# A change to a kernel

A Trainium2 kernel in Tile for eight cores. Each change is traced through the code before it is run; then its result is given, and at the end why.

## The inputs

From the reference program:

~~~python
D_MODEL = 1024
BATCH = 1
SEQ = 256
DEPTH = 2
CHUNK = 64
N_EVEN = (DEPTH + 1) // 2
N_ODD = DEPTH // 2
EPS = 1e-6
ADA_SCALE = 0.5
MIX_WIDTH = D_MODEL
POOL_WIDTH = MIX_WIDTH // 2
POOL_WINDOWS = (2, 4, 8, 16)
N_POOL = len(POOL_WINDOWS)
POOL_GROUP = POOL_WIDTH // N_POOL
S5_WIDTH = MIX_WIDTH - POOL_WIDTH
S5_GROUP = 16
S5_GROUPS = S5_WIDTH // S5_GROUP
S5_STATE = 64
S5_DT_MIN = 1e-3
S5_DT_MAX = 1e-1
M2_INNER = 2 * D_MODEL
M2_HEADDIM = 64
M2_HEADS = M2_INNER // M2_HEADDIM
M2_GROUPS = 8
M2_HPG = M2_HEADS // M2_GROUPS
M2_STATE = 128
M2_CONV = 4
M2_BC = M2_GROUPS * M2_STATE
M2_CONV_DIM = M2_INNER + 2 * M2_BC
M2_PROJ = M2_INNER + M2_CONV_DIM + M2_HEADS
M2_DT_MIN = 1e-3
M2_DT_MAX = 1e-1
FFN_HIDDEN = 2816
N_EXPERTS = 8
TOP_K = 2
EXPERT_HIDDEN = 3584
kernel_name = "hybrid_pool_s5_ssd_moe_streaming_trunk"
~~~

The reference program's inputs, by name, type and shape, before any split over the cores:

~~~text
x: bfloat16 [1, 256, 1024]
c: bfloat16 [1, 1024]
ada_w: bfloat16 [2, 1024, 6144]
ada_b: bfloat16 [2, 6144]
norm_g: bfloat16 [2, 4, 1024]
mix_w_in: bfloat16 [1, 1024, 1024]
pool_w: bfloat16 [1, 4, 128, 128]
pool_scale: bfloat16 [1, 512]
s5_lam_re: bfloat16 [1, 32, 64]
s5_lam_im: bfloat16 [1, 32, 64]
s5_log_step: bfloat16 [1, 32]
s5_b_re: bfloat16 [1, 32, 64, 16]
s5_b_im: bfloat16 [1, 32, 64, 16]
s5_c_re: bfloat16 [1, 32, 16, 64]
s5_c_im: bfloat16 [1, 32, 16, 64]
s5_d: bfloat16 [1, 512]
s5_w_glu: bfloat16 [1, 512, 512]
mix_w_out: bfloat16 [1, 1024, 1024]
ffn_w_gate: bfloat16 [1, 1024, 2816]
ffn_w_up: bfloat16 [1, 1024, 2816]
ffn_w_down: bfloat16 [1, 2816, 1024]
m2_w_in: bfloat16 [1, 1024, 6176]
m2_conv_w: bfloat16 [1, 4, 4096]
m2_conv_b: bfloat16 [1, 4096]
m2_dt_bias: bfloat16 [1, 32]
m2_a_log: bfloat16 [1, 32]
m2_d: bfloat16 [1, 32]
m2_norm_g: bfloat16 [1, 2048]
m2_w_out: bfloat16 [1, 2048, 1024]
moe_w_router: bfloat16 [1, 1024, 8]
moe_b_router: bfloat16 [1, 8]
moe_w_gate: bfloat16 [1, 8, 1024, 3584]
moe_w_up: bfloat16 [1, 8, 1024, 3584]
moe_w_down: bfloat16 [1, 8, 3584, 1024]
~~~

## The kernel

This version passes the check below. Parts that the changes do not touch are left out, as marked.

~~~python
import contextlib
import math
import ml_dtypes
import numpy as np
import concourse.bass as bass
from concourse import mybir
from concourse.kernels.custom_comms.mesh import (
    tile_mesh_allgather_device,
    tile_mesh_alltoall_device,
)
F32 = mybir.dt.float32
BF16 = mybir.dt.bfloat16
I32 = mybir.dt.int32
U32 = mybir.dt.uint32
AF = mybir.ActivationFunctionType
OP = mybir.AluOpType
AX = mybir.AxisListType
PSUM = bass.MemoryType.PSUM
RG = [list(range(8))]
P = 128
T = 256
D = 1024
ND = 8
EPS = 1e-6
CAP = 128
MAGIC = 12582912.0
def input_shard_spec():
    A = ("core_a", "core_b", "hbm")
# ... lines 29 to 85 left out
def kernel(tc, ins, outs):
# ... lines 87 to 89 left out
    V, S, G, PE, Q = nc.vector, nc.scalar, nc.gpsimd, nc.tensor, nc.sync
# ... lines 91 to 98 left out
    with (
        tc.tile_pool(name="const", bufs=1) as cp,
        tc.tile_pool(name="slots", bufs=17) as sp,
        tc.tile_pool(name="big", bufs=4) as bp,
        tc.tile_pool(name="psum", bufs=8, space=PSUM) as pp,
        contextlib.ExitStack() as stack,
        contextlib.ExitStack() as stack_m,
    ):
        uid = [0]
        def nm(s):
            uid[0] += 1
            return f"{s}_{uid[0]}"
        def ps(shape, dt=F32):
            n = nm("ps")
            return pp.tile(shape, dt, name=n, tag="ps")
        def slot(shape, dt=BF16):
            n = nm("slot")
            return sp.tile(shape, dt, name=n, tag="slot")
        def big(shape, dt=BF16):
            n = nm("big")
            return bp.tile(shape, dt, name=n, tag="big")
        cur = [None]
        def phase(name):
            stack.close()
            cur[0] = stack.enter_context(tc.tile_pool(name=name, bufs=1))
        def keep(shape, dt, name):
            return cp.tile(shape, dt, name=name, tag=name)
        def cst(shape, dt, name):
            return cur[0].tile(shape, dt, name=name, tag=name)
        def wk(shape, dt, tag, bufs=2):
            return cur[0].tile(shape, dt, name=nm(tag), tag=tag, bufs=bufs)
        def uk(shape, dt, tag, bufs=1):
            return cp.tile(shape, dt, name=nm(tag), tag=tag, bufs=bufs)
        phase("ph0")
        evac_i = [0]
        act_last = [None]
        def evac(out, in_):
            evac_i[0] += 1
            if evac_i[0] % 2:
                return V.tensor_copy(out=out, in_=in_)
            act_last[0] = S.copy(out=out, in_=in_)
            return act_last[0]
        def in_order(inst, before):
            tc.add_manual_dep(
                inst.ins,
                before.ins.name,
                mybir.DependencyInfo(mybir.DependencyClass.NoSync, mybir.DependencyReason.DATA),
                reason="engine_order",
            )
        def table(func, before):
            t = S.preload_act_table(func)
            in_order(t, before)
            return t
        todo = []
        def later(nbytes, fn):
            todo.append((nbytes, fn))
        def gated(inst, gate):
            if gate is not None:
                tc.add_manual_dep(
                    inst.ins,
                    gate.ins.name,
                    mybir.DependencyInfo(mybir.DependencyClass.Sync, mybir.DependencyReason.DATA),
                    reason="load_gate",
                )
        def release(gate, budget):
            left = budget * 1e6
            while todo and left > 0:
                n, fn = todo.pop(0)
                left -= n
                gated(fn(), gate)
# ... lines 169 to 173 left out
        S.dma_start(out=ca[:], in_=ca_d[:, :])
        S.dma_start(out=lam[:, 0, :], in_=ins["s5_lam_re"][0].rearrange("(k g) p -> k (g p)", k=2))
        S.dma_start(out=lam[:, 1, :], in_=ins["s5_lam_im"][0].rearrange("(k g) p -> k (g p)", k=2))
# ... lines 177 to 184 left out
        ident, iota, trow = ca[:, 0:128], ca[:, 128:256], ca[:, 128:384]
# ... lines 186 to 226 left out
        ustrict, causal = cb[:, 0:128], cb[:, 128:256]
        w_r = keep([P, ND, 8], BF16, "w_r")
        soon(lambda: G.dma_start(out=w_r[:], in_=ins["moe_w_router"][0].rearrange("(d p) e -> p d e", p=P)))
        b_r = keep([P, 8], BF16, "b_r")
        soon(lambda: G.dma_start(out=b_r[:], in_=ins["moe_b_router"][0:1, :].to_broadcast([P, 8])))
        eid = keep([P, 1], F32, "eid")
# ... lines 233 to 240 left out
        for hf in range(2):
# ... lines 242 to 251 left out
        for wt, key in ((w_fg, "ffn_w_gate"), (w_fu, "ffn_w_up")):
# ... lines 253 to 258 left out
        for i, wt in enumerate((ada_a1, ada_b1)):
            later(7.5e5, lambda i=i, wt=wt: Q.dma_start(out=wt[:], in_=ins["ada_w"][1, :, i * 3072 : (i + 1) * 3072]))
        wm = ins["m2_w_in"][0].rearrange("(d p) c -> p d c", p=P)
        w_ma = slot([P, ND, 512])
        w_mb = slot([P, ND, 264])
        for wt, o, off, mul, n in ((w_mb, 256, 6144, 4, 4), (w_ma, 256, 2048, 256, 256), (w_mb, 0, 4096, 128, 128), (w_mb, 128, 5120, 128, 128), (w_ma, 0, 0, 256, 256)):
            later(n * 2048, lambda wt=wt, o=o, off=off, mul=mul, n=n: Q.dma_start(out=wt[:, :, o : o + n], in_=wm[:, :, bass.ds(pid * mul + off, n)]))
        w_mo = slot([P, 2, D])
# ... lines 267 to 271 left out
        def expert_loads(put, store):
            for q in range(7):
                for key, v in (("g", wg_v), ("u", wu_v)):
                    def go(hf, key=key, v=v, q=q):
                        if hf == 0:
                            store[key].append(slot([P, ND, 512]))
                        return Q.dma_start(out=store[key][q][:, hf * 4 : hf * 4 + 4, :], in_=v[:, hf * 4 : hf * 4 + 4, q * 512 : (q + 1) * 512])
                    put(5e5, lambda go=go: go(0))
                    put(5e5, lambda go=go: go(1))
            for q in range(7):
                def god(hf, q=q):
                    if hf == 0:
                        store["d"].append(slot([P, 4, D]))
                    return Q.dma_start(out=store["d"][q][:, hf * 2 : hf * 2 + 2, :], in_=wd_v[:, q * 4 + hf * 2 : q * 4 + hf * 2 + 2, :])
# ... lines 286 to 310 left out
        def warm(n):
            o = ps([P, 512])
            for _ in range(n):
                PE.matmul(o[:, 0:384], lhsT=ident, rhs=ca[:, 0:384], start=True, stop=True)
        def transpose(out, in_, idn):
            PE.transpose(out, in_, idn)
# ... lines 317 to 319 left out
        def mod_mul(blocks):
            mp = ps([P, 512])
            for j, w in enumerate(blocks):
                PE.matmul(mp[:, j : j + 1], lhsT=w, rhs=cT[:], start=True, stop=True)
            return mp
        def mod_send(tag, mp, n):
            mine = keep([P, n], F32, "mm" + tag)
            g = V.tensor_copy(out=mine[:], in_=mp[:, 0:n])
            every = keep([P, 8, n], F32, "me" + tag)
            gates.append(g)
            tile_mesh_allgather_device(tc, every[:], mine[:], "R p f -> S p R f", replica_groups=RG)
            return every
        def blocks_of(t, n):
            return [t[:, j * 128 : (j + 1) * 128] for j in range(n)]
        def mod_recv(every, l, lo, n):
            m = mod[l][:, lo : lo + n]
            V.tensor_reduce(out=m, in_=every[:].rearrange("p r f -> p f r"), op=OP.add, axis=AX.X)
            V.tensor_add(out=m, in0=m, in1=adab[:, l, lo : lo + n])
        def norm_scale(l, i):
            V.scalar_tensor_tensor(out=gain[l][:, 2 * i, :], in0=mod[l][:, 8 + 24 * i : 16 + 24 * i], scalar=1.0, in1=ng[:, l, 2 * i, :], op0=OP.add, op1=OP.mult)
        def branch_gate(l, i):
            V.tensor_mul(out=gain[l][:, 2 * i + 1, :], in0=mod[l][:, 16 + 24 * i : 24 + 24 * i], in1=ng[:, l, 2 * i + 1, :])
        manual = tc.manual_schedule(engines={mybir.EngineType.DVE, mybir.EngineType.Activation, mybir.EngineType.PE, mybir.EngineType.Pool})
        stack_m.enter_context(manual)
        MUL, ADD, SUB = OP.mult, OP.add, OP.subtract
        TWO_PI = 6.283185
# ... lines 346 to 353 left out
        V.tensor_scalar(out=cth[:, 1:2], in0=cth[:, 0:1], scalar1=0.5, scalar2=0.5, op0=MUL, op1=ADD)
        V.tensor_mul(out=cT[:], in0=cth[:, 1:2], in1=cps[:, 0:1])
# ... lines 356 to 362 left out
        V.tensor_scalar(out=lr, in0=lp_[:, 0:2], scalar1=-1e-4, scalar2=None, op0=OP.min)
        V.tensor_copy(out=li, in_=lp_[:, 2:4])
        V.scalar_tensor_tensor(out=xn[:, 1, :], in0=x_tok[:, 1, :], scalar=1.0, in1=x_tok[:, 1, :], op0=MUL, op1=MUL, accum_out=ss[:, 1:2])
        mine_a = keep([P, 16], F32, "mma")
        V.tensor_copy(out=mine_a[:], in_=mpa[:, 0:16])
# ... lines 368 to 375 left out
        def interleave(*gens):
            live = list(gens)
            while live:
                for g in list(live):
                    try:
                        next(g)
                    except StopIteration:
                        live.remove(g)
        def newton(box):
            yield from rsqrt_steps(ss[:], [P, 2], 1.0 / D, "rs0", box)
# ... lines 386 to 407 left out
        S.activation(sn, phi, AF.Sin, scale=TWO_PI)
        S.activation(cs_, aph, AF.Sin, scale=-TWO_PI, bias=epsc[:, 1:2])
# ... lines 410 to 418 left out
        V.tensor_copy(out=par[:], in_=pt[:, 0:164])
# ... lines 420 to 434 left out
        def bk(ap):
            return ap.unsqueeze(2).to_broadcast([P, 2, 16])
        def table_steps():
            for k in range(2):
                V.tensor_scalar(out=ang[:, k * T : (k + 1) * T], in0=trow, scalar1=phi[:, k : k + 1], scalar2=None, op0=MUL)
                yield
            V.tensor_scalar(out=rnd, in0=ang, scalar1=MAGIC, scalar2=MAGIC, op0=ADD, op1=SUB)
            yield
            V.tensor_sub(out=ang, in0=ang, in1=rnd)
            S.activation(sinT, ang, AF.Sin, scale=TWO_PI)
            yield
            V.scalar_tensor_tensor(out=aab, in0=ang, scalar=-1.0, in1=ang, op0=MUL, op1=OP.max)
            S.activation(cosT, aab, AF.Sin, scale=-TWO_PI, bias=epsc[:, 1:2])
            yield
        def factor_steps():
# ... lines 450 to 475 left out
            for ri in range(2):
                for k in range(2):
                    V.tensor_tensor(
                        out=bbd[:, 2 * ri + k, :].rearrange("p (g h) -> p g h", g=4),
                        in0=bb[:, 4 + ri, k, :].unsqueeze(1).to_broadcast([P, 4, 16]),
                        in1=bmask[:, k, :].unsqueeze(2).to_broadcast([P, 4, 16]),
                        op=MUL,
                    )
            yield
        h0T = big([P, ND, T])
        def h0_steps():
            mod_recv(ev_a, 0, 0, 16)
# ... lines 488 to 490 left out
            for q in range(2):
                for dd in range(4):
                    d = 4 * q + dd
                    if q:
                        S.activation(h0T[:, d, :], hpzs[q][:, dd, :], AF.Identity, bias=m0[:, d : d + 1], scale=g0[:, 0, d : d + 1])
                    else:
                        V.tensor_scalar(out=h0T[:, d, :], in0=hpzs[q][:, dd, :], scalar1=g0[:, 0, d : d + 1], scalar2=m0[:, d : d + 1], op0=MUL, op1=ADD)
                        yield
        m0, g0 = mod[0], gain[0]
        tb_, fs_, hs_ = table_steps(), factor_steps(), h0_steps()
        for _ in range(2):
# ... lines 502 to 507 left out
        for i in range(2):
            for k in range(2):
                V.tensor_tensor(
                    out=cbd[:, i, k, :].rearrange("c (g p) -> c g p", g=2),
                    in0=sc[:, i, :].unsqueeze(1).to_broadcast([64, 2, 64]),
                    in1=cmask[:, k, :].unsqueeze(2).to_broadcast([64, 2, 64]),
                    op=MUL,
                )
# ... lines 516 to 520 left out
        for i in range(4):
            transpose(btp[:, i * 128 : (i + 1) * 128], bbd[:, i, :], ident)
        next(tb_)
        bT = cst([64, 4, P], BF16, "bT")
        V.tensor_copy(out=bT[:].rearrange("p a b -> p (a b)"), in_=btp[:])
        u5b = cst([64, T], BF16, "u5b")
        V.tensor_copy(out=u5b[:], in_=up[:, 0:T])
        u5s = cst([64, T], F32, "u5s")
        S.copy(out=u5s[:], in_=up[:, 0:T])
        bu = slot([P, 2, 512])
        for ri in range(2):
            b_ = ps([P, 512])
            for k in range(2):
                PE.matmul(b_[:, k * T : (k + 1) * T], lhsT=bT[:, 2 * ri + k, :], rhs=u5b[:], start=True, stop=True)
            (S.copy if ri else V.tensor_copy)(out=bu[:, ri, :], in_=b_[:])
        utp = ps([P, 512])
        for i in range(2):
            for d in range(ND):
                PE.matmul(utp[:, i * 128 : (i + 1) * 128], lhsT=h0T[:, d, i * 128 : (i + 1) * 128], rhs=w_in[:, d, 64:192], start=d == 0, stop=d == ND - 1)
        ut = cst([P, 2, P], BF16, "ut")
        act_last[0] = S.copy(out=ut[:].rearrange("p i c -> p (i c)"), in_=utp[:, 0:256])
        table(AF.Gelu_apprx_tanh, act_last[0])
        pop = ps([P, 512])
        for i in range(2):
# ... lines 545 to 551 left out
        def scan(z, w):
            for k in range(2):
                V.tensor_tensor_scan(
                    out=z[:, k * T : (k + 1) * T],
                    data0=mag[:, k : k + 1].to_broadcast([P, T]),
                    data1=w[:, k * T : (k + 1) * T],
                    initial=0.0,
                    op0=MUL,
                    op1=ADD,
                )
        V.tensor_mul(out=a0, in0=bur, in1=cosT)
        V.tensor_mul(out=a3, in0=bur, in1=sinT)
        V.tensor_mul(out=a1, in0=bui, in1=sinT)
        V.tensor_mul(out=a2, in0=bui, in1=cosT)
        V.tensor_add(out=wr, in0=a0, in1=a1)
        V.tensor_sub(out=wi_, in0=a2, in1=a3)
        scan(zr, wr)
        ctp = ps([P, 4, 64], BF16)
        for i in range(2):
            for k in range(2):
                transpose(ctp[:, 2 * i + k, :], cbd[:, i, k, :], ident[0:64, 0:64])
        cTm = cst([P, 6, 64], BF16, "cTm")
        S.copy(out=cTm[:, 0:2, :], in_=ctp[:, 0:2, :])
        S.activation(cTm[:, 2:4, :], ctp[:, 0:2, :], AF.Copy, scale=-1.0)
        S.activation(cTm[:, 4:6, :], ctp[:, 2:4, :], AF.Copy, scale=-1.0)
        mpb = mod_mul(blocks_of(ada_b0, 32))
        V.tensor_mul(out=pr[:, 0, :], in0=zr, in1=cosT)
        V.tensor_mul(out=pr[:, 2, :], in0=zr, in1=sinT)
        scan(zi, wi_)
        ev_b = mod_send("b", mpb, 32)
        V.tensor_mul(out=pr[:, 1, :], in0=zi, in1=sinT)
        V.tensor_mul(out=pr[:, 3, :], in0=zi, in1=cosT)
# ... lines 584 to 591 left out
        V.scalar_tensor_tensor(out=ypre[:], in0=u5s[:], scalar=s5d, in1=yp[0:64, 0:T], op0=MUL, op1=ADD)
        yg = cst([64, T], BF16, "yg")
        gt = S.activation(yg[:], ypre[:], AF.Gelu_apprx_tanh)
        release(gt, 1.2)
        yga = cst([64, 8, T], BF16, "yga")
        tile_mesh_allgather_device(tc, yga[:], yg[:], "R p f -> S p R f", replica_groups=RG)
        pooled = cst([P, T], BF16, "pooled")
        V.tensor_mul(out=pooled[:], in0=pop[:, 0:T], in1=invc[:])
        ymix = cst([P, T], BF16, "ymix")
        ypp = ps([P, 512])
        PE.matmul(ypp[64:128, 0:T], lhsT=pool_w[:], rhs=pooled[:], start=True, stop=True)
        S.activation(ymix[64:128, :], ypp[64:128, 0:T], AF.Copy, scale=psc)
        warm(12)
        gl = ps([P, 512])
        for r in range(8):
            PE.matmul(gl[0:64, 0:T], lhsT=w_glu[:, r, :], rhs=yga[:, r, :], start=r == 0, stop=r == 7)
        sg = cst([64, T], F32, "sg")
        S.activation(sg[:], gl[0:64, 0:T], AF.Tanh, scale=0.5)
        V.tensor_scalar(out=sg[:], in0=sg[:], scalar1=0.5, scalar2=0.5, op0=MUL, op1=ADD)
        V.tensor_mul(out=ymix[0:64, :], in0=sg[:], in1=yg[:])
        def down(rs_in, pairs):
            last = None
            for d0 in range(0, ND, 2):
                o = ps([P, 512])
                for dd in range(2):
                    d = d0 + dd
                    for k, (w, a) in enumerate(pairs):
                        PE.matmul(o[:, dd * T : (dd + 1) * T], lhsT=w[:, d * 128 : (d + 1) * 128], rhs=a, start=k == 0, stop=k == len(pairs) - 1)
                last = evac(
                    rs_in[:, :, d0 * 32 : d0 * 32 + 64].rearrange("p s (d t) -> p d s t", d=2),
                    o[:].rearrange("p (d s t) -> p d s t", d=2, s=8),
                )
            return last
        rs_in = big([P, 8, 256])
        gt = down(rs_in, [(w_out, ymix[:])])
        release(gt, 1.2)
        xT = keep([P, ND, 32], F32, "xT")
        xp = ps([P, 512], BF16)
        for d in range(ND):
            transpose(xp[:, d * 32 : (d + 1) * 32], x_own[:, d * 128 : (d + 1) * 128], ident[0:32, 0:32])
        V.tensor_copy(out=xT[:].rearrange("p d t -> p (d t)"), in_=xp[:, 0:256])
        def flat(ap):
            return ap.rearrange("p d t -> p (d t)")
        def bc_t(ap):
            return ap.unsqueeze(1).to_broadcast([P, ND, 32])
        def bc_d(ap):
            return ap.unsqueeze(2).to_broadcast([P, ND, 32])
        def exchange_reduce(rs_in, extra=False, nwarm=10):
            f = 288 if extra else 256
            rs_out = big([P, 8, f])
            tile_mesh_alltoall_device(tc, rs_out[:], rs_in[:], replica_groups=RG)
            table(AF.Sqrt, act_last[0])
            warm(nwarm)
            acc = ps([P, ND, 32])
            for r in range(8):
                PE.matmul(flat(acc[:]), lhsT=ident, rhs=rs_out[:, r, 0:256], start=r == 0, stop=r == 7)
            return acc, rs_out
        def sumsq(src):
            sqt = uk([P, ND, 32], BF16, "sqt")
            S.activation(sqt[:], src, AF.Square)
            o = ps([P, 512])
            for d in range(ND):
                PE.matmul(o[:, 0:32], lhsT=ones, rhs=sqt[:, d, :], start=d == 0, stop=d == ND - 1)
            return o[:, 0:32]
        def inv_rms(sm, n, tag):
            s = uk([P, 32], F32, tag + "s")
            act_last[0] = S.activation(s[:], sm, AF.Sqrt, scale=1.0 / n, bias=epsc[:, 0:1])
            r = uk([P, 32], F32, tag + "r")
            V.reciprocal(out=r[:], in_=s[:])
            return r
        def add_branch(acc, gain, pre=None):
            sm = sumsq(acc[:])
            ga = uk([P, ND, 32], F32, "ga")
            V.tensor_tensor(out=ga[:], in0=acc[:], in1=bc_d(gain), op=OP.mult)
            if pre is not None:
                sv = uk([P, 32], F32, "sv")
                V.tensor_mul(out=sv[:], in0=sm, in1=pre[:])
                V.tensor_mul(out=sv[:], in0=sv[:], in1=pre[:])
                sm = sv[:]
            r = inv_rms(sm, D, "ra")
            if pre is not None:
                r2_ = uk([P, 32], F32, "r2_")
                V.tensor_mul(out=r2_[:], in0=r[:], in1=pre[:])
                r = r2_
            t = uk([P, ND, 32], F32, "tb")
            V.tensor_tensor(out=t[:], in0=ga[:], in1=bc_t(r[:]), op=OP.mult)
            V.tensor_add(out=flat(xT[:]), in0=flat(xT[:]), in1=flat(t[:]))
        def modulated(gain, shift, budget, func, nwarm=14):
            sm = sumsq(xT[:])
            xg = uk([P, ND, 32], F32, "xg")
            V.tensor_tensor(out=xg[:], in0=xT[:], in1=bc_d(gain), op=OP.mult)
            r = inv_rms(sm, D, "rm")
            table(func, act_last[0])
            t = uk([P, ND, 32], F32, "tc")
            V.tensor_tensor(out=t[:], in0=xg[:], in1=bc_t(r[:]), op=OP.mult)
            h = uk([P, ND, 32], BF16, "hown", bufs=2)
            gt = V.tensor_tensor(out=h[:], in0=t[:], in1=bc_d(shift), op=OP.add)
            release(gt, budget)
            ha = big([P, 8, 256])
            tile_mesh_allgather_device(tc, ha[:], flat(h[:]), "R p f -> S p R f", replica_groups=RG)
            warm(nwarm)
            return ha
        acc, _ = exchange_reduce(rs_in)
        mod_recv(ev_b, 0, 16, 32)
        branch_gate(0, 0)
        norm_scale(0, 1)
        branch_gate(0, 1)
        add_branch(acc, g0[:, 1, :])
        ha = modulated(g0[:, 2, :], m0[:, 24:32], 2.4, AF.Silu, nwarm=0)
        ev_c = mod_send("c", mod_mul(blocks_of(ada_a1, 24) + blocks_of(ada_b1, 24)), 48)
        warm(8)
        hpf = keep([4, 4], F32, "hpf")
        V.tensor_copy(out=hpf[:, 0:3], in_=hp[:])
        S.activation(hpf[:, 3:4], hpf[:, 1:2], AF.Exp)
        drh = keep([4, 2], F32, "drh")
        V.tensor_scalar(out=drh[:], in0=cf[0:4, 516:518], scalar1=hpf[:, 2:3], scalar2=None, op0=OP.mult)
        cvp = ps([P, 4, 8], BF16)
        for b in range(4):
            transpose(cvp[:, b, 0:5], cvr[:, b * 128 : (b + 1) * 128], ident[0:5, 0:5])
        cv = keep([P, 4, 5], F32, "cv")
        V.tensor_copy(out=cv[:], in_=cvp[:, :, 0:5])
        mnp = ps([P, 512], BF16)
        transpose(mnp[:, 0:2], m2n[:], ident[0:2, 0:2])
        m2ng = keep([P, 2], F32, "m2ng")
        V.tensor_copy(out=m2ng[:], in_=mnp[:, 0:2])
        dps = ps([P, 512])
        PE.matmul(dps[:, 0:2], lhsT=cf[0:4, 518:646], rhs=drh[:], start=True, stop=True)
        dcol = keep([P, 2], F32, "dcol")
        V.tensor_copy(out=dcol[:], in_=dps[:, 0:2])
        cdg = slot([P, 16, P])
        for k in range(4):
            for b in range(4):
                V.tensor_scalar(out=cdg[:, 4 * k + b, :], in0=ident, scalar1=cv[:, b, k : k + 1], scalar2=None, op0=OP.mult)
        phase("ph1")
        def hd(ha, d):
            return ha[:, :, d * 32 : (d + 1) * 32]
        act = cst([P, 3, T], BF16, "ffn_act")
        for b, w in ((0, 128), (1, 128), (2, 96)):
            gp, upz = ps([P, 512]), ps([P, 512])
            for o, wt in ((gp, w_fg), (upz, w_fu)):
                for d in range(ND):
                    PE.matmul(o[0:w, 0:T], lhsT=wt[:, d, b * 128 : b * 128 + w], rhs=hd(ha, d), start=d == 0, stop=d == ND - 1)
            gs = wk([P, T], F32, "gs")
            S.activation(gs[0:w, :], gp[0:w, 0:T], AF.Silu)
            V.tensor_mul(out=act[0:w, b, :], in0=gs[0:w, :], in1=upz[0:w, 0:T])
        rs_in = big([P, 8, 256])
        gt = down(rs_in, [(w_fd[:, 0, :], act[:, 0, :]), (w_fd[:, 1, :], act[:, 1, :]), (w_fd[0:96, 2, :], act[0:96, 2, :])])
        release(gt, 1.2)
        mod_recv(ev_c, 1, 0, 48)
        for i in range(2):
            norm_scale(1, i)
            branch_gate(1, i)
        acc, _ = exchange_reduce(rs_in)
        add_branch(acc, g0[:, 3, :])
        m1, g1 = mod[1], gain[1]
        ha = modulated(g1[:, 0, :], m1[:, 0:8], 4.5, AF.Softplus)
        phase("ph2")
        asel = cst([4, 516], F32, "asel")
        V.tensor_scalar(out=asel[:], in0=cf[0:4, 0:516], scalar1=hpf[:, 3:4], scalar2=-1.0, op0=OP.mult, op1=OP.mult)
        xbc = cst([P, 4, 3 + T], BF16, "xbc")
        V.memset(xbc[:, :, 0:3], 0.0)
        def proj(wt, lo, n):
            o = ps([P, 512])
            for d in range(ND):
                PE.matmul(o[0:n, 0:T], lhsT=wt[:, d, lo : lo + n], rhs=hd(ha, d), start=d == 0, stop=d == ND - 1)
            return o[0:n, 0:T]
        onesf = ones_row(cst, V)
        dtp = proj(w_mb, 256, 4)
        dtr = cst([4, 2, T], F32, "dtr")
        dtv, csv = (dtr[:, i, :] for i in range(2))
        table(AF.Exp, S.activation(dtv, dtp, AF.Softplus, bias=hpf[:, 0:1]))
        V.tensor_tensor_scan(out=csv, data0=onesf[:], data1=dtv, initial=0.0, op0=OP.mult, op1=OP.add)
        def project(b, wt, lo):
            evac(xbc[:, b, 3 : 3 + T], proj(wt, lo, 128))
        project(2, w_mb, 0)
        project(3, w_mb, 128)
        tkp = ps([P, 512])
        for i in range(2):
            tsl = slice(i * 128, (i + 1) * 128)
            transpose(tkp[:, 4 * i : 4 * i + 4], dtv[:, tsl], identf[0:4, 0:4])
            PE.matmul(tkp[:, 8 + 4 * i : 12 + 4 * i], lhsT=csv[:, tsl], rhs=asel[:, 0:4], start=True, stop=True)
        tok = cst([P, 2, 2, 4], F32, "tok")
        V.tensor_copy(out=tok[:].rearrange("p a b c -> p (a b c)"), in_=tkp[:, 0:16])
        csb = [ps([P, 512]) for _ in range(2)]
        for j in range(4):
            PE.matmul(csb[j // 2][:, (j % 2) * T : (j % 2 + 1) * T], lhsT=asel[:, 4 + 128 * j : 132 + 128 * j], rhs=csv, start=True, stop=True)
        project(0, w_ma, 256)
        project(1, w_ma, 384)
        dec = cst([P, 4, 384], BF16, "dec")
        last = None
        for j in range(4):
            src = csb[j // 2][:, (j % 2) * T : (j % 2 + 1) * T]
            seg = wk([P, 384], F32, "seg")
            V.tensor_scalar(out=seg[:, 0:256], in0=src, scalar1=tok[:, 1, 0, j : j + 1], scalar2=0.0, op0=OP.subtract, op1=OP.min)
            V.tensor_scalar(out=seg[:, 256:384], in0=src[:, 128:256], scalar1=tok[:, 1, 1, j : j + 1], scalar2=0.0, op0=OP.subtract, op1=OP.min)
            last = S.activation(dec[:, j, :], seg[:], AF.Exp)
        table(AF.Silu, last)
        xc = cst([P, 4, T], BF16, "xc")
        for b in (2, 3, 0, 1):
            o = ps([P, 512])
            for k in range(4):
                PE.matmul(o[:, 0:T], lhsT=cdg[:, 4 * k + b, :], rhs=xbc[:, b, k : k + T], start=k == 0, stop=k == 3)
            in_order(S.activation(xc[:, b, :], o[:, 0:T], AF.Silu, bias=cv[:, b, 4:5]), last)
        cbp = ps([P, 512])
        PE.matmul(cbp[:, 0:256], lhsT=xc[:, 2, 0:128], rhs=xc[:, 3, :], start=True, stop=True)
        PE.matmul(cbp[:, 256:384], lhsT=xc[:, 2, 128:256], rhs=xc[:, 3, 128:256], start=True, stop=True)
        xtp = ps([P, 2, 256], BF16)
        for i in range(2):
            for b in range(2):
                transpose(xtp[:, i, b * 128 : (b + 1) * 128], xc[:, b, i * 128 : (i + 1) * 128], ident)
        zs = cst([P, 2, T], F32, "zs")
        for b in range(2):
            in_order(S.activation(zs[:, b, :], proj(w_ma, b * 128, 128), AF.Silu), last)
        cbm = cst([P, 384], BF16, "cbm")
        V.tensor_mul(out=cbm[:, 0:128], in0=cbp[:, 0:128], in1=causal)
        V.tensor_mul(out=cbm[:, 256:384], in0=cbp[:, 256:384], in1=causal)
        S.copy(out=cbm[:, 128:256], in_=cbp[:, 128:256])
        xst = cst([P, 2, 4, 64], BF16, "xst")
        for i in range(2):
            V.tensor_tensor(
                out=xst[:, i],
                in0=xtp[:, i, :].rearrange("p (j c) -> p j c", j=4),
                in1=tok[:, 0, i, :].unsqueeze(2).to_broadcast([P, 4, 64]),
                op=OP.mult,
            )
        ytp = [ps([P, 512]) for _ in range(2)]
        for j in range(4):
            mm = wk([P, 384], BF16, "mm")
            V.tensor_mul(out=mm[:], in0=dec[:, j, :], in1=cbm[:])
            o = ytp[j // 2][(j % 2) * 64 : (j % 2 + 1) * 64, 0:T]
            PE.matmul(o, lhsT=xst[:, 0, j, :], rhs=mm[:, 0:256], start=True, stop=False)
            PE.matmul(o[:, 128:256], lhsT=xst[:, 1, j, :], rhs=mm[:, 256:384], start=False, stop=True)
        gy = cst([P, 2, T], BF16, "gy")
        sq2 = cst([P, 2, T], F32, "sq2")
        for b in range(2):
            yb = wk([P, T], F32, "yb")
            V.scalar_tensor_tensor(out=yb[:], in0=xc[:, b, :], scalar=dcol[:, b : b + 1], in1=ytp[b][:, 0:T], op0=OP.mult, op1=OP.add)
            V.tensor_mul(out=yb[:], in0=yb[:], in1=zs[:, b, :])
            S.activation(sq2[:, b, :], yb[:], AF.Square)
            V.tensor_scalar(out=gy[:, b, :], in0=yb[:], scalar1=m2ng[:, b : b + 1], scalar2=None, op0=OP.mult)
        rs_in = big([P, 8, 288])
        V.tensor_add(out=rs_in[:, :, 256:288], in0=sq2[:, 0, :].rearrange("p (s t) -> p s t", s=8), in1=sq2[:, 1, :].rearrange("p (s t) -> p s t", s=8))
        gt = down(rs_in, [(w_mo[:, 0, :], gy[:, 0, :]), (w_mo[:, 1, :], gy[:, 1, :])])
        release(gt, 1.2)
        acc, rs_out = exchange_reduce(rs_in, extra=True)
        ssp = ps([P, 512])
        for r in range(8):
            PE.matmul(ssp[:, 0:32], lhsT=ones, rhs=rs_out[:, r, 256:288], start=r == 0, stop=r == 7)
        rm = inv_rms(ssp[:, 0:32], 2048, "rq")
        add_branch(acc, g1[:, 1, :], pre=rm)
        ha = modulated(g1[:, 2, :], m1[:, 24:32], 100.0, AF.Silu)
        phase("ph3")
        hc = big([P, ND, T])
        for hf, cp_ in ((0, V.tensor_copy), (1, S.copy)):
            cp_(
                out=hc[:, 4 * hf : 4 * hf + 4, :].rearrange("p d (r t) -> p d r t", r=8),
                in_=ha[:].rearrange("p r (d t) -> p d r t", d=ND)[:, 4 * hf : 4 * hf + 4],
            )
        sel = cst([P, 2], BF16, "sel")
        gate = cst([P, 2], F32, "gate")
        for i in range(2):
            lp = ps([P, 512])
            for d in range(ND):
                PE.matmul(lp[:, 0:8], lhsT=hc[:, d, i * 128 : (i + 1) * 128], rhs=w_r[:, d, :], start=d == 0, stop=d == ND - 1)
            lg = wk([P, 8], F32, "lg")
            V.tensor_add(out=lg[:], in0=lp[:, 0:8], in1=b_r[:])
            tv = wk([P, 8], F32, "tv")
            ti = wk([P, 8], U32, "ti")
            V.max_with_indices(tv[:], ti[:], lg[:])
            tf = wk([P, 2], F32, "tf")
            V.tensor_copy(out=tf[:], in_=ti[:, 0:2])
            mk = wk([P, 2], F32, "mk")
            V.tensor_scalar(out=mk[:], in0=tf[:], scalar1=eid[:, 0:1], scalar2=None, op0=OP.is_equal)
            df = wk([P, 2], F32, "df")
            V.tensor_sub(out=df[:, 0:1], in0=tv[:, 0:1], in1=tv[:, 1:2])
            S.activation(df[:, 1:2], df[:, 0:1], AF.Tanh, scale=0.5)
            w2 = wk([P, 2], F32, "w2")
            V.tensor_scalar(out=w2[:, 0:1], in0=df[:, 1:2], scalar1=0.5, scalar2=0.5, op0=OP.mult, op1=OP.add)
            V.tensor_scalar(out=w2[:, 1:2], in0=df[:, 1:2], scalar1=-0.5, scalar2=0.5, op0=OP.mult, op1=OP.add)
            V.tensor_add(out=sel[:, i : i + 1], in0=mk[:, 0:1], in1=mk[:, 1:2])
            V.tensor_mul(out=w2[:], in0=w2[:], in1=mk[:])
            V.tensor_add(out=gate[:, i : i + 1], in0=w2[:, 0:1], in1=w2[:, 1:2])
        ht = big([P, 2, D])
        for i in range(2):
            hq = ps([P, D], BF16)
            for d in range(ND):
                transpose(hq[:, d * 128 : (d + 1) * 128], hc[:, d, i * 128 : (i + 1) * 128], ident)
            S.copy(out=ht[:, i, :], in_=hq[:])
        selp = ps([P, 512])
        PE.matmul(selp[:, 0:1], lhsT=ustrict, rhs=sel[:, 0:1], start=True, stop=True)
        PE.matmul(selp[:, 1:2], lhsT=ones, rhs=sel[:, 0:1], start=True, stop=False)
        PE.matmul(selp[:, 1:2], lhsT=ustrict, rhs=sel[:, 1:2], start=False, stop=True)
        PE.matmul(selp[:, 2:3], lhsT=ones, rhs=sel[:, 0:1], start=True, stop=False)
        PE.matmul(selp[:, 2:3], lhsT=ones, rhs=sel[:, 1:2], start=False, stop=True)
        pos = cst([P, 3], F32, "pos")
        V.tensor_copy(out=pos[:], in_=selp[:, 0:3])
        self_ = cst([P, 2], F32, "self_")
        V.tensor_copy(out=self_[:], in_=sel[:])
        cnt = cst([1, 2], I32, "cnt")
        V.tensor_copy(out=cnt[:, 0:1], in_=pos[0:1, 2:3])
        V.tensor_scalar(out=cnt[:, 1:2], in0=pos[0:1, 2:3], scalar1=1.0, scalar2=float(CAP), op0=OP.max, op1=OP.min)
        gu = [ps([P, 4, P]) for _ in range(4)]
        for t in gu:
            V.memset(t[:], 0.0)
        rs_in = big([P, 8, 256])
        def expert_pass(first, width):
            if first == 0:
                wts = first_pass
            else:
                wts = {"g": [], "u": [], "d": []}
                expert_loads(lambda n, fn: fn(), wts)
            w_g, w_u, w_d = wts["g"], wts["u"], wts["d"]
            pm = cst([P, 2, P], BF16, f"pm{first}")
            pg = cst([P, 2, P], BF16, f"pg{first}")
            po = cst([P, 2], F32, f"po{first}")
            V.tensor_scalar(out=po[:], in0=pos[:, 0:2], scalar1=float(-first), scalar2=None, op0=OP.add)
            for i in range(2):
                V.tensor_scalar(out=pm[:, i, :], in0=iota, scalar1=po[:, i : i + 1], scalar2=self_[:, i : i + 1], op0=OP.is_equal, op1=OP.mult)
                V.tensor_scalar(out=pg[:, i, :], in0=pm[:, i, :], scalar1=gate[:, i : i + 1], scalar2=None, op0=OP.mult)
            hs = cst([P, ND, P], BF16, f"hs{first}")
            for q in range(2):
                o = ps([P, 4, P])
                for dd in range(4):
                    d = 4 * q + dd
                    for i in range(2):
                        PE.matmul(o[:, dd, :], lhsT=ht[:, i, d * 128 : (d + 1) * 128], rhs=pm[:, i, :], start=i == 0, stop=i == 1)
                evac(hs[:, 4 * q : 4 * q + 4, :], o[:])
            ptp = ps([P, T], BF16)
            for i in range(2):
                transpose(ptp[:, i * 128 : (i + 1) * 128], pg[:, i, :], ident)
            pT = cst([P, T], BF16, f"pT{first}")
            evac(pT[:], ptp[:])
            ac = cst([P, 28, P], BF16, "moe_act")
            for q in range(7):
                gp, up_ = gu[2 * (q % 2)], gu[2 * (q % 2) + 1]
                for o, wt in ((gp, w_g[q]), (up_, w_u[q])):
                    for b in range(4):
                        for d in range(ND):
                            oo, hh = o[:, b, :], hs[:, d, :]
                            if width is not None:
                                oo, hh = oo.shape_from_register(width), hh.shape_from_register(width)
                            PE.matmul(oo, lhsT=wt[:, d, b * 128 : (b + 1) * 128], rhs=hh, start=d == 0, stop=d == ND - 1)
                gs = wk([P, 4, P], F32, "mgs")
                S.activation(gs[:], gp[:], AF.Silu)
                V.tensor_mul(out=ac[:, 4 * q : 4 * q + 4, :], in0=gs[:], in1=up_[:])
            yo = [ps([P, 512]) for _ in range(2)]
            for k in range(28):
                for hf in range(2):
                    PE.matmul(yo[hf][:], lhsT=ac[:, k, :], rhs=w_d[k // 4][:, k % 4, hf * 512 : (hf + 1) * 512], start=k == 0, stop=k == 27)
            ys = cst([P, D], BF16, f"ys{first}")
            for hf in range(2):
                evac(ys[:, hf * 512 : (hf + 1) * 512], yo[hf][:])
            return ys, pT
        stack_m.close()
# ... lines 946 to 948 left out
        with tc.manual_schedule(engines={mybir.EngineType.PE}):
            PE.move_shape([width], [((1, n_w),)])
            ys, pT = expert_pass(0, width)
        down(rs_in, [(ys, pT[:])])
        warm(8)
        with tc.If(n_e > CAP):
            ys2, pT2 = expert_pass(CAP, None)
            down(rs_in, [(ys, pT[:]), (ys2, pT2[:])])
        acc, _ = exchange_reduce(rs_in, nwarm=0)
        add_branch(acc, g1[:, 3, :])
        xb = uk([P, ND, 32], BF16, "hown", bufs=2)
        V.tensor_copy(out=flat(xb[:]), in_=flat(xT[:]))
        op_ = ps([P, 256], BF16)
        for d in range(ND):
            q = d // 2
            transpose(op_[32 * q : 32 * q + 32, (d % 2) * 128 : (d % 2 + 1) * 128], xb[:, d, :], ident)
        of = cst([P, 256], BF16, "of")
        V.tensor_copy(out=of[:], in_=op_[:])
        oa = big([P, 8, 256])
        tile_mesh_allgather_device(tc, oa[:], of[:], "R p f -> S p R f", replica_groups=RG)
        ov = outs[0][0].rearrange("(r t) f -> t r f", r=8)
        for q in range(4):
            (Q, S)[q % 2].dma_start(out=ov[:, :, q * 256 : (q + 1) * 256], in_=oa[32 * q : 32 * q + 32, :, :])
def ones_row(cst, V):
    t = cst([4, T], F32, "ones_row")
    V.memset(t[:], 1.0)
    return t
~~~

## The check

Each version is built for the chip and then run in the instruction-level simulator with its race detector on. The run must end, and the outputs must be finite and agree with the reference within bounds. A version can fail by a data race, a semaphore race, a deadlock, NaN or inf, wrong values, a read of memory that it has not written, or a refusal by the build. The simulator fills memory that was never written with NaN and refuses most reads of bytes that still belong to an earlier tile. Tile gives a tile its slot at its first write; tiles of one tag take their slots in the order in which the code first writes them, while other ready work may be reordered; a deadlock over slots is found when the kernel is built.

## Change 1, to the kernel above

~~~diff
--- before.py
+++ after.py
@@ -609,7 +609,7 @@
         S.activation(sg[:], gl[0:64, 0:T], AF.Tanh, scale=0.5)
         V.tensor_scalar(out=sg[:], in0=sg[:], scalar1=0.5, scalar2=0.5, op0=MUL, op1=ADD)
         V.tensor_mul(out=ymix[0:64, :], in0=sg[:], in1=yg[:])
-        def down(rs_in, pairs):
+        def down(rs_in, pairs, between=None):
             last = None
             for d0 in range(0, ND, 2):
                 o = ps([P, 512])
@@ -617,6 +617,8 @@
                     d = d0 + dd
                     for k, (w, a) in enumerate(pairs):
                         PE.matmul(o[:, dd * T : (dd + 1) * T], lhsT=w[:, d * 128 : (d + 1) * 128], rhs=a, start=k == 0, stop=k == len(pairs) - 1)
+                if d0 == 2 and between is not None:
+                    between()
                 last = evac(
                     rs_in[:, :, d0 * 32 : d0 * 32 + 64].rearrange("p s (d t) -> p d s t", d=2),
                     o[:].rearrange("p (d s t) -> p d s t", d=2, s=8),
@@ -697,7 +699,7 @@
         norm_scale(0, 1)
         branch_gate(0, 1)
         add_branch(acc, g0[:, 1, :])
-        ha = modulated(g0[:, 2, :], m0[:, 24:32], 2.4, AF.Silu, nwarm=0)
+        ha = modulated(g0[:, 2, :], m0[:, 24:32], 3.2, AF.Silu, nwarm=0)
         ev_c = mod_send("c", mod_mul(blocks_of(ada_a1, 24) + blocks_of(ada_b1, 24)), 48)
         warm(8)
         hpf = keep([4, 4], F32, "hpf")
@@ -744,70 +746,81 @@
         acc, _ = exchange_reduce(rs_in)
         add_branch(acc, g0[:, 3, :])
         m1, g1 = mod[1], gain[1]
-        ha = modulated(g1[:, 0, :], m1[:, 0:8], 4.5, AF.Softplus)
+        ha = modulated(g1[:, 0, :], m1[:, 0:8], 5.0, AF.Softplus)
         phase("ph2")
         asel = cst([4, 516], F32, "asel")
         V.tensor_scalar(out=asel[:], in0=cf[0:4, 0:516], scalar1=hpf[:, 3:4], scalar2=-1.0, op0=OP.mult, op1=OP.mult)
         xbc = cst([P, 4, 3 + T], BF16, "xbc")
         V.memset(xbc[:, :, 0:3], 0.0)
-        def proj(wt, lo, n):
-            o = ps([P, 512])
+        def proj(o, wt, lo, n):
             for d in range(ND):
-                PE.matmul(o[0:n, 0:T], lhsT=wt[:, d, lo : lo + n], rhs=hd(ha, d), start=d == 0, stop=d == ND - 1)
-            return o[0:n, 0:T]
+                PE.matmul(o, lhsT=wt[:, d, lo : lo + n], rhs=hd(ha, d), start=d == 0, stop=d == ND - 1)
         onesf = ones_row(cst, V)
-        dtp = proj(w_mb, 256, 4)
+        dtp = ps([4, 512])
+        proj(dtp[:, 0:T], w_mb, 256, 4)
         dtr = cst([4, 2, T], F32, "dtr")
         dtv, csv = (dtr[:, i, :] for i in range(2))
-        table(AF.Exp, S.activation(dtv, dtp, AF.Softplus, bias=hpf[:, 0:1]))
+        table(AF.Exp, S.activation(dtv, dtp[:, 0:T], AF.Softplus, bias=hpf[:, 0:1]))
         V.tensor_tensor_scan(out=csv, data0=onesf[:], data1=dtv, initial=0.0, op0=OP.mult, op1=OP.add)
-        def project(b, wt, lo):
-            evac(xbc[:, b, 3 : 3 + T], proj(wt, lo, 128))
-        project(2, w_mb, 0)
-        project(3, w_mb, 128)
+        bcp = ps([P, 2, T])
+        for b in range(2):
+            proj(bcp[:, b, :], w_mb, b * 128, 128)
+        V.tensor_copy(out=xbc[:, 2:4, 3 : 3 + T], in_=bcp[:])
         tkp = ps([P, 512])
         for i in range(2):
             tsl = slice(i * 128, (i + 1) * 128)
+            PE.matmul(tkp[:, 8 + 4 * i : 12 + 4 * i], lhsT=csv[:, tsl], rhs=asel[:, 0:4], start=True, stop=True)
             transpose(tkp[:, 4 * i : 4 * i + 4], dtv[:, tsl], identf[0:4, 0:4])
-            PE.matmul(tkp[:, 8 + 4 * i : 12 + 4 * i], lhsT=csv[:, tsl], rhs=asel[:, 0:4], start=True, stop=True)
         tok = cst([P, 2, 2, 4], F32, "tok")
-        V.tensor_copy(out=tok[:].rearrange("p a b c -> p (a b c)"), in_=tkp[:, 0:16])
+        tokf = tok[:].rearrange("p a b c -> p (a b c)")
+        V.tensor_copy(out=tokf[:, 0:8], in_=tkp[:, 0:8])
+        V.tensor_scalar(out=tokf[:, 8:16], in0=tkp[:, 8:16], scalar1=-1.0, scalar2=None, op0=OP.mult)
         csb = [ps([P, 512]) for _ in range(2)]
         for j in range(4):
             PE.matmul(csb[j // 2][:, (j % 2) * T : (j % 2 + 1) * T], lhsT=asel[:, 4 + 128 * j : 132 + 128 * j], rhs=csv, start=True, stop=True)
-        project(0, w_ma, 256)
-        project(1, w_ma, 384)
+        xsp = ps([P, 2, T])
+        for b in range(2):
+            proj(xsp[:, b, :], w_ma, 256 + b * 128, 128)
+        V.tensor_copy(out=xbc[:, 0:2, 3 : 3 + T], in_=xsp[:])
         dec = cst([P, 4, 384], BF16, "dec")
         last = None
         for j in range(4):
             src = csb[j // 2][:, (j % 2) * T : (j % 2 + 1) * T]
-            seg = wk([P, 384], F32, "seg")
-            V.tensor_scalar(out=seg[:, 0:256], in0=src, scalar1=tok[:, 1, 0, j : j + 1], scalar2=0.0, op0=OP.subtract, op1=OP.min)
-            V.tensor_scalar(out=seg[:, 256:384], in0=src[:, 128:256], scalar1=tok[:, 1, 1, j : j + 1], scalar2=0.0, op0=OP.subtract, op1=OP.min)
-            last = S.activation(dec[:, j, :], seg[:], AF.Exp)
+            S.activation(dec[:, j, 0:256], src, AF.Exp, bias=tok[:, 1, 0, j : j + 1])
+            last = S.activation(dec[:, j, 256:384], src[:, 128:256], AF.Exp, bias=tok[:, 1, 1, j : j + 1])
         table(AF.Silu, last)
         xc = cst([P, 4, T], BF16, "xc")
-        for b in (2, 3, 0, 1):
-            o = ps([P, 512])
-            for k in range(4):
-                PE.matmul(o[:, 0:T], lhsT=cdg[:, 4 * k + b, :], rhs=xbc[:, b, k : k + T], start=k == 0, stop=k == 3)
-            in_order(S.activation(xc[:, b, :], o[:, 0:T], AF.Silu, bias=cv[:, b, 4:5]), last)
+        for b0 in (2, 0):
+            o = ps([P, 2, T])
+            for b in (b0, b0 + 1):
+                for k in range(4):
+                    PE.matmul(o[:, b - b0, :], lhsT=cdg[:, 4 * k + b, :], rhs=xbc[:, b, k : k + T], start=k == 0, stop=k == 3)
+            for b in (b0, b0 + 1):
+                S.activation(xc[:, b, :], o[:, b - b0, :], AF.Silu, bias=cv[:, b, 4:5])
+        zp = ps([P, 2, T])
+        proj(zp[:, 0, :], w_ma, 0, 128)
         cbp = ps([P, 512])
         PE.matmul(cbp[:, 0:256], lhsT=xc[:, 2, 0:128], rhs=xc[:, 3, :], start=True, stop=True)
         PE.matmul(cbp[:, 256:384], lhsT=xc[:, 2, 128:256], rhs=xc[:, 3, 128:256], start=True, stop=True)
+        proj(zp[:, 1, :], w_ma, 128, 128)
+        cbm = cst([P, 384], BF16, "cbm")
+        V.tensor_mul(out=cbm[:, 0:128], in0=cbp[:, 0:128], in1=causal)
+        V.tensor_copy(out=cbm[:, 128:256], in_=cbp[:, 128:256])
+        V.tensor_mul(out=cbm[:, 256:384], in0=cbp[:, 256:384], in1=causal)
         xtp = ps([P, 2, 256], BF16)
         for i in range(2):
             for b in range(2):
                 transpose(xtp[:, i, b * 128 : (b + 1) * 128], xc[:, b, i * 128 : (i + 1) * 128], ident)
         zs = cst([P, 2, T], F32, "zs")
-        for b in range(2):
-            in_order(S.activation(zs[:, b, :], proj(w_ma, b * 128, 128), AF.Silu), last)
-        cbm = cst([P, 384], BF16, "cbm")
-        V.tensor_mul(out=cbm[:, 0:128], in0=cbp[:, 0:128], in1=causal)
-        V.tensor_mul(out=cbm[:, 256:384], in0=cbp[:, 256:384], in1=causal)
-        S.copy(out=cbm[:, 128:256], in_=cbp[:, 128:256])
+        S.activation(zs[:], zp[:], AF.Silu)
+        mms = []
+        def mixing(j):
+            mm = wk([P, 384], BF16, "mm", bufs=4)
+            V.scalar_tensor_tensor(out=mm[:], in0=dec[:, j, :], scalar=1.0, in1=cbm[:], op0=OP.min, op1=OP.mult)
+            mms.append(mm)
         xst = cst([P, 2, 4, 64], BF16, "xst")
         for i in range(2):
+            mixing(i)
             V.tensor_tensor(
                 out=xst[:, i],
                 in0=xtp[:, i, :].rearrange("p (j c) -> p j c", j=4),
@@ -816,22 +829,30 @@
             )
         ytp = [ps([P, 512]) for _ in range(2)]
         for j in range(4):
-            mm = wk([P, 384], BF16, "mm")
-            V.tensor_mul(out=mm[:], in0=dec[:, j, :], in1=cbm[:])
+            if j >= 2:
+                mixing(j)
+            mm = mms[j]
             o = ytp[j // 2][(j % 2) * 64 : (j % 2 + 1) * 64, 0:T]
             PE.matmul(o, lhsT=xst[:, 0, j, :], rhs=mm[:, 0:256], start=True, stop=False)
             PE.matmul(o[:, 128:256], lhsT=xst[:, 1, j, :], rhs=mm[:, 256:384], start=False, stop=True)
+        zsg = cst([P, 2, T], F32, "zsg")
+        for b in range(2):
+            S.activation(zsg[:, b, :], zs[:, b, :], AF.Copy, scale=m2ng[:, b : b + 1])
         gy = cst([P, 2, T], BF16, "gy")
         sq2 = cst([P, 2, T], F32, "sq2")
+        ybs = []
         for b in range(2):
             yb = wk([P, T], F32, "yb")
             V.scalar_tensor_tensor(out=yb[:], in0=xc[:, b, :], scalar=dcol[:, b : b + 1], in1=ytp[b][:, 0:T], op0=OP.mult, op1=OP.add)
-            V.tensor_mul(out=yb[:], in0=yb[:], in1=zs[:, b, :])
-            S.activation(sq2[:, b, :], yb[:], AF.Square)
-            V.tensor_scalar(out=gy[:, b, :], in0=yb[:], scalar1=m2ng[:, b : b + 1], scalar2=None, op0=OP.mult)
+            V.tensor_mul(out=gy[:, b, :], in0=yb[:], in1=zsg[:, b, :])
+            ybs.append(yb)
+        for b in range(2):
+            V.tensor_mul(out=sq2[:, b, :], in0=ybs[b][:], in1=zs[:, b, :])
+        S.activation(sq2[:], sq2[:], AF.Square)
         rs_in = big([P, 8, 288])
-        V.tensor_add(out=rs_in[:, :, 256:288], in0=sq2[:, 0, :].rearrange("p (s t) -> p s t", s=8), in1=sq2[:, 1, :].rearrange("p (s t) -> p s t", s=8))
-        gt = down(rs_in, [(w_mo[:, 0, :], gy[:, 0, :]), (w_mo[:, 1, :], gy[:, 1, :])])
+        def sq_sum():
+            V.tensor_add(out=rs_in[:, :, 256:288], in0=sq2[:, 0, :].rearrange("p (s t) -> p s t", s=8), in1=sq2[:, 1, :].rearrange("p (s t) -> p s t", s=8))
+        gt = down(rs_in, [(w_mo[:, 0, :], gy[:, 0, :]), (w_mo[:, 1, :], gy[:, 1, :])], sq_sum)
         release(gt, 1.2)
         acc, rs_out = exchange_reduce(rs_in, extra=True)
         ssp = ps([P, 512])
@@ -841,42 +862,48 @@
         add_branch(acc, g1[:, 1, :], pre=rm)
         ha = modulated(g1[:, 2, :], m1[:, 24:32], 100.0, AF.Silu)
         phase("ph3")
+        gu = [ps([P, 4, P]) for _ in range(4)]
+        for t in gu:
+            V.memset(t[:], 0.0)
         hc = big([P, ND, T])
-        for hf, cp_ in ((0, V.tensor_copy), (1, S.copy)):
+        for lo, hi, cp_ in ((0, 3, V.tensor_copy), (5, 8, S.copy), (3, 5, V.tensor_copy)):
             cp_(
-                out=hc[:, 4 * hf : 4 * hf + 4, :].rearrange("p d (r t) -> p d r t", r=8),
-                in_=ha[:].rearrange("p r (d t) -> p d r t", d=ND)[:, 4 * hf : 4 * hf + 4],
+                out=hc[:, lo:hi, :].rearrange("p d (r t) -> p d r t", r=8),
+                in_=ha[:].rearrange("p r (d t) -> p d r t", d=ND)[:, lo:hi],
             )
-        sel = cst([P, 2], BF16, "sel")
-        gate = cst([P, 2], F32, "gate")
-        for i in range(2):
-            lp = ps([P, 512])
+        def tokens(d, i):
+            return hc[:, d, i * 128 : (i + 1) * 128]
+        lp = ps([P, 2, 8])
+        for i in range(2):
             for d in range(ND):
-                PE.matmul(lp[:, 0:8], lhsT=hc[:, d, i * 128 : (i + 1) * 128], rhs=w_r[:, d, :], start=d == 0, stop=d == ND - 1)
-            lg = wk([P, 8], F32, "lg")
-            V.tensor_add(out=lg[:], in0=lp[:, 0:8], in1=b_r[:])
-            tv = wk([P, 8], F32, "tv")
-            ti = wk([P, 8], U32, "ti")
-            V.max_with_indices(tv[:], ti[:], lg[:])
-            tf = wk([P, 2], F32, "tf")
-            V.tensor_copy(out=tf[:], in_=ti[:, 0:2])
-            mk = wk([P, 2], F32, "mk")
-            V.tensor_scalar(out=mk[:], in0=tf[:], scalar1=eid[:, 0:1], scalar2=None, op0=OP.is_equal)
-            df = wk([P, 2], F32, "df")
-            V.tensor_sub(out=df[:, 0:1], in0=tv[:, 0:1], in1=tv[:, 1:2])
-            S.activation(df[:, 1:2], df[:, 0:1], AF.Tanh, scale=0.5)
-            w2 = wk([P, 2], F32, "w2")
-            V.tensor_scalar(out=w2[:, 0:1], in0=df[:, 1:2], scalar1=0.5, scalar2=0.5, op0=OP.mult, op1=OP.add)
-            V.tensor_scalar(out=w2[:, 1:2], in0=df[:, 1:2], scalar1=-0.5, scalar2=0.5, op0=OP.mult, op1=OP.add)
-            V.tensor_add(out=sel[:, i : i + 1], in0=mk[:, 0:1], in1=mk[:, 1:2])
-            V.tensor_mul(out=w2[:], in0=w2[:], in1=mk[:])
-            V.tensor_add(out=gate[:, i : i + 1], in0=w2[:, 0:1], in1=w2[:, 1:2])
-        ht = big([P, 2, D])
+                PE.matmul(lp[:, i, :], lhsT=tokens(d, i), rhs=w_r[:, d, :], start=d == 0, stop=d == ND - 1)
+        hqs = []
         for i in range(2):
             hq = ps([P, D], BF16)
             for d in range(ND):
-                transpose(hq[:, d * 128 : (d + 1) * 128], hc[:, d, i * 128 : (i + 1) * 128], ident)
-            S.copy(out=ht[:, i, :], in_=hq[:])
+                transpose(hq[:, d * 128 : (d + 1) * 128], tokens(d, i), ident)
+            hqs.append(hq)
+        lg = cst([P, 2, 8], F32, "lg")
+        V.tensor_tensor(out=lg[:], in0=lp[:], in1=b_r[:].unsqueeze(1).to_broadcast([P, 2, 8]), op=OP.add)
+        tv = cst([P, 2, 8], F32, "tv")
+        ti = cst([P, 2, 8], U32, "ti")
+        for i in range(2):
+            V.max_with_indices(tv[:, i, :], ti[:, i, :], lg[:, i, :])
+        tf = cst([P, 2, 2], F32, "tf")
+        V.tensor_copy(out=tf[:], in_=ti[:, :, 0:2])
+        mk = cst([P, 2, 2], F32, "mk")
+        V.tensor_scalar(out=mk[:], in0=tf[:], scalar1=eid[:, 0:1], scalar2=None, op0=OP.is_equal)
+        sel = cst([P, 2], BF16, "sel")
+        V.tensor_add(out=sel[:], in0=mk[:, :, 0], in1=mk[:, :, 1])
+        self_ = cst([P, 2], F32, "self_")
+        V.tensor_add(out=self_[:], in0=mk[:, :, 0], in1=mk[:, :, 1])
+        df = cst([P, 2], F32, "df")
+        V.tensor_sub(out=df[:], in0=tv[:, :, 0], in1=tv[:, :, 1])
+        th = cst([P, 2], F32, "th")
+        ht = big([P, 2, D])
+        S.copy(out=ht[:, 0, :], in_=hqs[0][:])
+        S.activation(th[:], df[:], AF.Tanh, scale=0.5)
+        S.copy(out=ht[:, 1, :], in_=hqs[1][:])
         selp = ps([P, 512])
         PE.matmul(selp[:, 0:1], lhsT=ustrict, rhs=sel[:, 0:1], start=True, stop=True)
         PE.matmul(selp[:, 1:2], lhsT=ones, rhs=sel[:, 0:1], start=True, stop=False)
@@ -885,14 +912,16 @@
         PE.matmul(selp[:, 2:3], lhsT=ones, rhs=sel[:, 1:2], start=False, stop=True)
         pos = cst([P, 3], F32, "pos")
         V.tensor_copy(out=pos[:], in_=selp[:, 0:3])
-        self_ = cst([P, 2], F32, "self_")
-        V.tensor_copy(out=self_[:], in_=sel[:])
+        gate = cst([P, 2], F32, "gate")
+        w2 = cst([P, 2, 2], F32, "w2")
         cnt = cst([1, 2], I32, "cnt")
         V.tensor_copy(out=cnt[:, 0:1], in_=pos[0:1, 2:3])
         V.tensor_scalar(out=cnt[:, 1:2], in0=pos[0:1, 2:3], scalar1=1.0, scalar2=float(CAP), op0=OP.max, op1=OP.min)
-        gu = [ps([P, 4, P]) for _ in range(4)]
-        for t in gu:
-            V.memset(t[:], 0.0)
+        def gate_steps():
+            V.tensor_scalar(out=w2[:, :, 0], in0=th[:], scalar1=0.5, scalar2=0.5, op0=OP.mult, op1=OP.add)
+            V.tensor_scalar(out=w2[:, :, 1], in0=th[:], scalar1=-0.5, scalar2=0.5, op0=OP.mult, op1=OP.add)
+            V.tensor_mul(out=w2[:], in0=w2[:], in1=mk[:])
+            V.tensor_add(out=gate[:], in0=w2[:, :, 0], in1=w2[:, :, 1])
         rs_in = big([P, 8, 256])
         def expert_pass(first, width):
             if first == 0:
@@ -907,6 +936,9 @@
             V.tensor_scalar(out=po[:], in0=pos[:, 0:2], scalar1=float(-first), scalar2=None, op0=OP.add)
             for i in range(2):
                 V.tensor_scalar(out=pm[:, i, :], in0=iota, scalar1=po[:, i : i + 1], scalar2=self_[:, i : i + 1], op0=OP.is_equal, op1=OP.mult)
+            if first == 0:
+                gate_steps()
+            for i in range(2):
                 V.tensor_scalar(out=pg[:, i, :], in0=pm[:, i, :], scalar1=gate[:, i : i + 1], scalar2=None, op0=OP.mult)
             hs = cst([P, ND, P], BF16, f"hs{first}")
             for q in range(2):
~~~

### Trace

1. The hunks in order:
 - `down` gains `between`, called after the matmuls of `d0 == 2`. It touches `rs_in` and no new bank.
 - Load budgets rise from 2.4 to 3.2 and from 4.5 to 5.0 (tag `slot`, queue `Q`).
 - `proj` takes its output. `bcp`, `xsp`, `zp` and the conv outputs become `[P, 2, T]` fp32, one bank each. `dtp` is `[4, 512]`.
 - The order of writes in `tkp` is swapped, and `tok`'s second half is negated.
 - `seg` and its clamp at 0 go. ACT computes Exp from PSUM with a bias, and `min` 1.0 moves into `mixing`.
 - `mm` has four buffers, `zsg` is new, `sq2` is squared in place, and the `sq2` sum runs inside `down`.
 - In ph3, `gu` is allocated and zeroed first, `hc` is copied in three parts, the router handles both halves at once, and `gate_steps` moves into `expert_pass`.

2. `down`. Does the callback leave part of `rs_in` unwritten, or change which tile is first? The evacuations write columns 0 to 63, 64 to 127, 128 to 191 and 192 to 255; `sq_sum` writes 256 to 287. The exchange comes after `down`, so every column has a writer. Other callers pass no `between`. Only one `big` tile is being first written here, so tag order is unchanged. `sq_sum` needs only ACT's Square and PE does not wait on it in that trip, so no cycle forms.

3. Budgets. Could an expert slot now precede `cdg = slot(...)` and block it? Visible items are two of 0.75 MB, then 8192, 524288, 262144, 262144 and 524288 bytes, then `w_mo`; earlier ones are left out. The extra 0.8 MB may pull in one or two expert halves of 0.5 MB, and two halves share one slot. Named tiles live at `cdg` are w_fg, w_fu, w_fd, ada_a1, ada_b1, w_ma, w_mb and w_mo: at most 8 if all use this tag, plus about three expert tiles and `cdg`, making about 12 of 17. With 5.0 at the next `modulated`, about 10 halves are added, or 5 slots, while the FFN and ada tiles are already dead. About 10 expert tiles plus w_ma, w_mb, w_mo and `cdg` is 14. The hidden list prevents an exact count, but a margin remains.

4. Two groups in one bank. In `bcp`, `b=0` runs eight matmuls with start at d=0 and stop at d=7, and `b=1` then starts at column 256. The Trainium skill's PSUM page says the first-matmul flag clears the bank's written bits but not its data, so the finished half keeps its values. `xsp` is the same. In the conv output, all four taps of the first block finish before the next block's start. `zp[:, 0]` is complete before `cbp`, and `zp[:, 1]` starts afterwards. No partial group is interrupted. Each reader is written after both halves, and Tile adds that wait. Each half is 1024 bytes, so a tile is exactly 2048 bytes.

5. `tkp` and `tok`. Matmuls write 8:12 and 12:16, transposes 0:4 and 4:8. The matmul for i=1 follows the transpose for i=0, but each region is a single write with start. Flat index 8+4i+j is `tok[:, 1, i, j]`, now holding the negative. Exp receives `src + bias`, the old `src - tok`. The bias is an fp32 `[P, 1]` in SBUF, legal on ACT.

6. Exp without the clamp. For causal entries the argument is at most about 0, so `min` 1.0 replaces the clamp at 0 exactly. For columns before the partition's token it is positive, and can be A times the sum of up to 127 steps. If A were 10 and the step 0.07, it would reach 89, beyond fp32's exponential limit of about 88.7. Does that inf reach an output? `mixing` computes `min(dec, 1.0)` first, giving 1, then multiplies by `cbm`, which is finite and 0 there through `causal`. The product is 0, not NaN. Columns 128:256 pair partitions of the first half with later tokens, so they never overflow. What remains is inf inside `dec` on the way, which depends on the A and step values not printed. It stays a possibility.

7. Issue order and banks in ph2. The PSUM sequence is dtp, bcp, tkp, csb0, csb1, xsp, conv, conv: eight. `zp` then needs one bank released, and `dtp` is released by the Softplus activation, which comes before all of those on ACT. `cbp` and `xtp` take the banks of `bcp` and `tkp`, released by DVE copies that need only earlier PE work. `ytp` and the `down` tiles take csb and conv banks released by Exp and Silu. No release waits on a later PE instruction. ACT's program order replaces the dropped `in_order` calls, since ACT is under the manual schedule.

8. `mixing` and the tail. Trips i=0,1 make mm 0 and 1, and j=2,3 make 2 and 3; four buffers hold all. Both `yb` live in two buffers. `zsg` is `zs` times `m2ng`, so `gy = yb * zs * m2ng`, as before. `sq2` is `yb * zs`, squared over both halves in place element by element. Space: `seg` gives back 3072 bytes, `mm` adds 1536 and `zsg` 2048, a net 512.

9. Evacuation parity. Four `evac` calls leave with `project`, so alternation afterwards is unchanged. The added `tensor_copy` calls read PSUM on DVE with one PSUM input, which is legal; `cbp` with SBUF `causal` is too.

10. ph3 banks. `gu` holds four, `lp` one, `hqs` two, `selp` one: eight. Earlier tiles have readers issued before. In `expert_pass`, `o` twice and `ptp` take banks of `lp`, `hqs` and `selp`, and `yo` takes two of those four. `gu` is zeroed before the register-width matmuls, so the unused columns read by Silu are written. The `big` order remains ha, hc, ht, rs_in.

11. Router. The `hc` copies cover 0:3, 5:8 and 3:5, all eight. `lg` is `[P, 2, 8]`, `max_with_indices` gets eight values per half, and `mk[:, :, 0] + mk[:, :, 1]` gives `sel` and `self_`. `df` is written before the Tanh reads it. The broadcast of `b_r` is on its free axis.

12. `gate_steps`. It runs when `first == 0`, before `pg` reads `gate`; the pass with CAP comes later and reads the same tile. `th`, `mk` and `w2` live in the ph3 pool. The work lies outside the DVE manual schedule, where tile dependencies still order it. `cnt` reads only `pos`, so the register lines are not affected.

13. Weighing. No race, slot cycle or unwritten read was found, and the arithmetic is equivalent on used entries. The riskiest new access is the unclamped Exp into `dec`; `op0=OP.min` with 1.0 before the multiply closes it for the output. An infinite intermediate remains the leading way to fail, with the hidden slot list behind it. The forecast is a pass.

Verdict before the run: it passes the check (chance of passing: 72 in 100).

### Result

The version produced NaN or inf.

~~~text
concourse.bass_interp.WorkerFailure: Worker process crashed during simulation: 3 (exit code 1), 4 (exit code 1), 5 (exit code 1), 6 (exit code 1), 7 (exit code 1), 8 (exit code 1)
Worker 3 raised bass_rust.NonfiniteError: dt.float32@ps_124_1044_set+128:[[512, 128], [1, 128]]_acted has 97 nonfinite elements, 0.592041015625%
(The other workers' errors are in this exception's `raised`, and on stderr.)
~~~

## Trying a fix

Step 6 found it: the unclamped Exp overflows before `mixing` applies 1.0. `ps_124` at +128, 128 by 128, fits `src[:, 128:256]`; 97 of 16384 elements, 0.592 percent, are nonfinite. Other workers' texts are not shown. The clamp at 0 must precede Exp, in both diagonal blocks.

~~~diff
--- before.py
+++ after.py
@@ -787,6 +787,8 @@
         for j in range(4):
             src = csb[j // 2][:, (j % 2) * T : (j % 2 + 1) * T]
-            S.activation(dec[:, j, 0:256], src, AF.Exp, bias=tok[:, 1, 0, j : j + 1])
-            last = S.activation(dec[:, j, 256:384], src[:, 128:256], AF.Exp, bias=tok[:, 1, 1, j : j + 1])
+            seg = wk([P, 384], F32, "seg")
+            V.tensor_scalar(out=seg[:, 0:256], in0=src, scalar1=tok[:, 1, 0, j : j + 1], scalar2=0.0, op0=OP.add, op1=OP.min)
+            V.tensor_scalar(out=seg[:, 256:384], in0=src[:, 128:256], scalar1=tok[:, 1, 1, j : j + 1], scalar2=0.0, op0=OP.add, op1=OP.min)
+            last = S.activation(dec[:, j, :], seg[:], AF.Exp)
         table(AF.Silu, last)
         xc = cst([P, 4, T], BF16, "xc")
~~~

Every Exp argument is now at most 0, so `dec` lies between 0 and 1; adding the negated `tok` keeps the old arithmetic. The two `seg` buffers return, so ph2 holds 3584 bytes per partition more than the passing kernel, against a total not fully printed. DVE frees the `csb` banks without waiting on later PE work. A fault hidden in ph3 or in the slot budgets is the larger remaining risk. Chance of passing: 83 in 100.

The patched version passed the check.

The run confirms that clamping before Exp removes the non-finite results; the values behind them stay unseen, and the patch was not run on a chip. It cures the fault. It gives up the Exp straight from PSUM with a bias, also for columns 128:256 of the first block, which step 6 found safe. `op0=OP.min` in `mixing` is now redundant. The forecast's "without waiting on later PE work" is false: before `seg`, DVE copies `xsp`, whose matmuls follow those of `csb`.

## Why change 1 failed

The deciding rule comes from the message: the simulator rejects an activation result that is not finite, whatever later code makes of it. Before the change, the two `tensor_scalar` lines with `op1=OP.min` and `scalar2=0.0` kept every Exp argument at most 0, the masked entries included.

On a chip only the checker objects, since the code takes the minimum with 1.0 before the causal zero multiplies the entry (not run).

The trace in hindsight. Step 6 had the mechanism and then weighed it wrongly. It asked "Does that inf reach an output?", although the check also fails on inf on the way, and settled only the output through `min(dec, 1.0)`. Step 13 then let that `min` decide for a pass.

The printed code gave more warning. `M2_DT_MAX = 1e-1` as a nominal step gives 12.7 over 127 steps, so A near 7 is enough, and the Softplus output is not capped in the kernel. The deleted lines clamped before Exp, a sign that positive arguments were expected. The values of A are not printed, so the size could only be estimated.

Step 7 is loose as well: counting tiles in order, the four `down` tiles would follow into the banks of `xsp`, the two conv tiles and `zp`, not those of `csb`. This does not change its finding, and the patched version built and ran. The byte sums of step 8 recount correctly for the change; the patched version takes the 3072 bytes of `seg` again.

To carry over. When a clamp moves from before an Exp to after it, bound the largest argument over the masked entries too, because the simulator rejects a non-finite activation result even where a later minimum and mask remove it.
